# A change to a kernel

A Trainium2 kernel in Tile. Each change is traced through the code before it is run; then its result is given, and at the end why.

## The inputs

From the reference program:

~~~python
D_MODEL = 1024
BATCH = 1
SEQ = 256
DEPTH = 2
DEC_BATCH = 1
DEC_SEQ = 1024
PAST_LEN = 256
GRID_W = 64
N_EVEN = (DEPTH + 1) // 2
N_ODD = DEPTH // 2
EPS = 1e-6
ROPE_BASE = 10000.0
NEG_INF = -1e30
Q_BLOCK = 128
A_HEADS = 16
A_KV_HEADS = 4
A_HEAD_DIM = 64
A_WIDTH = A_HEADS * A_HEAD_DIM
A_KV_WIDTH = A_KV_HEADS * A_HEAD_DIM
WINDOW = 128
BLOCK = 128
B_HEADS = 4
B_HEAD_DIM = 256
B_WIDTH = B_HEADS * B_HEAD_DIM
B_CHUNK = 64
B_CONV = 3
C_HEADS = 16
C_NOPE = 64
C_ROPE = 32
C_VDIM = 64
C_Q_RANK = 384
C_KV_RANK = 256
C_WIDTH = C_HEADS * C_VDIM
AB_SIZES = [A_WIDTH, A_KV_WIDTH, A_KV_WIDTH, A_WIDTH, B_WIDTH, B_WIDTH, B_WIDTH, B_WIDTH, B_WIDTH, 4 * B_HEADS]
AB_IN = sum(AB_SIZES)
AB_SPLITS = [sum(AB_SIZES[:i + 1]) for i in range(len(AB_SIZES) - 1)]
C_SIZES = [C_Q_RANK, C_KV_RANK, C_ROPE, C_WIDTH]
C_IN = sum(C_SIZES)
C_SPLITS = [sum(C_SIZES[:i + 1]) for i in range(len(C_SIZES) - 1)]
kernel_name = "hybrid_dit_swa_mlstm_mla_step"
F32 = jnp.float32
~~~

The reference program's inputs, by name, type and shape:

~~~text
x_prompt: float32 [1, 256, 1024]
x_sample: float32 [1, 1024, 1024]
cache_a_k: float32 [1, 1, 256, 4, 64]
cache_a_v: float32 [1, 1, 256, 4, 64]
state_b_mem: float32 [1, 1, 2, 4, 256, 256]
state_b_norm: float32 [1, 1, 2, 4, 256]
state_b_max: float32 [1, 1, 2, 4]
cache_c_kv: float32 [1, 1, 256, 256]
cache_c_krope: float32 [1, 1, 256, 32]
c: float32 [1, 1024]
c_ctx: float32 [1024]
norm_g: float32 [2, 1024]
w_mod: float32 [2, 1024, 3072]
b_mod: float32 [2, 3072]
w_in_ab: float32 [1, 1024, 7696]
sink_a: float32 [1, 16]
conv_b: float32 [1, 3, 2048]
gate_bias_b: float32 [1, 16]
norm_b: float32 [1, 1024]
w_out_ab: float32 [1, 2048, 1024]
w_in_c: float32 [1, 1024, 1696]
q_norm_c: float32 [1, 384]
w_qb_c: float32 [1, 384, 1536]
kv_norm_c: float32 [1, 256]
w_kvb_c: float32 [1, 256, 2048]
w_out_c: float32 [1, 1024, 1024]
final_norm: float32 [1024]
~~~

## The kernel

This version passes the check below. Parts that the changes do not touch are left out, as marked.

~~~python
import itertools
from contextlib import ExitStack
from functools import partial
import numpy as np
import concourse.bass as bass
import concourse.tile as tile
from concourse import mybir
F32 = mybir.dt.float32
F32R = mybir.dt.float32r
BF16 = mybir.dt.bfloat16
AF = mybir.ActivationFunctionType
ALU = mybir.AluOpType
AX = mybir.AxisListType
PSUM = bass.MemoryType.PSUM
DRAM = bass.MemoryType.DRAM
D = 1024
# ... lines 17 to 20 left out
NT = T // 128
# ... lines 22 to 66 left out
class Kern:
    def __init__(self, tc, I, O, dbg):
        self.tc, self.nc, self.I, self.O, self.dbg = tc, tc.nc, I, O, dbg
# ... lines 70 to 81 left out
    def nm(self, s):
        self.uid += 1
        return f"{s}_{self.uid}"
    def mm(self, out, lhsT, rhs, start, stop):
        return self.nc.tensor.matmul(out, lhsT, rhs, start=start, stop=stop)
# ... lines 87 to 100 left out
    def ps(self):
        return self.bank("mm" if "mm" in self.psum else "S")
# ... lines 103 to 113 left out
def body(tc, I, O, dbg=None, stop_at=None):
    K = Kern(tc, I, O, dbg)
    with ExitStack() as ctx:
        K.const = ctx.enter_context(tc.tile_pool(name="const", bufs=1))
        K.dram = ctx.enter_context(tc.tile_pool(name="dram", bufs=1, space=DRAM))
        K.left = lambda n: tc.alloc_tile_pool(name=n, bufs=1, side="left", reuse_waits="tile")
        K.right = lambda n: tc.alloc_tile_pool(name=n, bufs=1, side="right", reuse_waits="tile")
        K.set_psum(S=6, T=2)
# ... lines 122 to 128 left out
        for use in g:
# ... lines 130 to 133 left out
    for use in waiting:
# ... lines 135 to 151 left out
    K.small = small
    K.ident = small[:, 0, :]
    K.mbf = c.tile([128, 3, 128], BF16, tag="mbf", name="mbf")
# ... lines 155 to 159 left out
    K.vpad = unit[:, 1:5].rearrange("p (a e) -> p a e", a=2)
    K.sel = [unit[:, 1:3], unit[:, 0:2]]
    K.mhalf = c.tile([128, 1], F32, tag="mhalf", name="mhalf")
# ... lines 163 to 165 left out
    K.condT = c.tile([128, 16], F32, tag="condT", name="condT")
# ... lines 167 to 177 left out
    K.gcol = c.tile([128, 16], F32, tag="gcol", name="gcol")
# ... lines 179 to 183 left out
    K.bcol = sp.tile([128, 16], F32, tag="bcol", name="bcol")
# ... lines 185 to 188 left out
    K.modd = [K.t(K.dram, [2, 3 * D], F32, f"modd{l}") for l in range(2)]
    K.A = [None, None]
    K.Bm = [None, None]
# ... lines 192 to 199 left out
def mod_start(K, pool, k, ws):
    nc, l, c = K.nc, 0, K.const
    if k == 0:
        K.A[l], K.Bm[l] = [c.tile([128, 2, 8], F32, tag=f"{n}{l}", name=f"{n}{l}") for n in "AB"]
    ps = K.ps()
    for i in range(2):
        for j in range(KD):
            K.mm(ps[0:2, i * 128:(i + 1) * 128], K.condT[:, j:16:8], ws[i][:, j, :], j == 0, j == KD - 1)
# ... lines 208 to 225 left out
    K.A[l], K.Bm[l] = A, B
def mod_steps(K, p, blocks, ahead, width=512):
    nc = K.nc
    parts = [(l, f, k) for l, f in blocks for k in range(KD)]
    asked = []
    def ask():
        if parts:
            l, f, k = parts.pop(0)
            w = K.t(p, [128, width], F32, "mw", ahead)
            K.dma(w, K.I["w_mod"][l, k * 128:(k + 1) * 128, f:f + width])
            asked.append(w)
    def total(l, f, acc):
        ps = K.ps()
        for cd in range(2):
            K.mm(ps[0:2, 0:width], K.sel[cd], acc[:, cd], cd == 0, cd == 1)
        bm = K.t(p, [2, width], F32, "bmod", 1)
        K.dma(bm, K.I["b_mod"][l:l + 1, f:f + width].to_broadcast([2, width]))
        nc.vector.scalar_tensor_tensor(bm, ps[0:2, 0:width], 0.5, bm, ALU.mult, ALU.add)
        K.dma(K.modd[l][:, f:f + width], bm)
    for _ in range(ahead):
        ask()
    late = None
    for l, f in blocks:
        acc = K.t(p, [128, 2, width], F32, "macc", 2)
        for k in range(KD):
            w = asked.pop(0)
            for cd in range(2):
                c = K.condT[:, cd * KD + k:cd * KD + k + 1]
                if k == 0:
                    nc.vector.tensor_scalar(acc[:, cd], w, c, None, ALU.mult)
                else:
                    nc.vector.scalar_tensor_tensor(acc[:, cd], w, c, acc[:, cd], ALU.mult, ALU.add)
            ask()
            if late and k == 5:
                late()
                late = None
            yield
        late = partial(total, l, f, acc)
    if late:
        late()
class DenseBlock:
    def __init__(self, K, wp, cols, fn, bufs, width, src="w_in_ab"):
        self.K, self.wp, self.cols, self.fn, self.bufs, self.width = K, wp, cols, fn, bufs, width
        self.src, self.w, self.wf, self.when, self.asked = K.I[src][0], [], [], [], 0
    def ask(self):
        K, F, a = self.K, sum(n for _, n in self.cols), 2 * self.asked
# ... lines 272 to 278 left out
    def split(self):
        K, F, wf = self.K, sum(n for _, n in self.cols), self.wf.pop(0)
# ... lines 281 to 291 left out
    def run(self):
        units = self.fn(self.w)
        if self.K.pairs:
            for half in range(2):
                for u in units[0:2]:
                    u.products(half, 2)
                    yield u.cost / 2
            units = units[2:]
        for u in units:
            n = u.cost if self.K.pairs else 2 * u.cost
            for i in range(n):
                u.products(i, n)
                yield u.cost / n
class Unit:
    def __init__(self, K, w, fs, F, h, l, done, across):
        self.K, self.w, self.fs, self.F, self.h, self.l, self.done, self.across = K, w, fs, F, h, l, done, across
        self.n = F if across else h.shape[2]
        self.cost = 2 if self.n == 512 else 1
    def products(self, part, n):
        K = self.K
        if not part:
            self.ps = K.ps()
        for k in range(part * KD // n, (part + 1) * KD // n):
            a, b = [t[:, self.fs:self.fs + self.F] for t in self.w[k]]
            h, l = self.h[:, k, :], self.l[:, k, :]
            for i, (x, y) in enumerate(((h, a), (h, b), (l, a)) if self.across else ((a, h), (a, l), (b, h))):
                K.mm(self.ps[0:128, 0:self.n], x, y, k + i == 0, k == KD - 1 and i == 2)
# ... lines 319 to 327 left out
def weave(main, n, side, total, lag=0):
    spent = 0
    for i in range(n):
        next(main, None)
        while spent * n < (i + 1 - lag) * total:
            spent += next(side, total)
    for _ in side:
        pass
class Dense:
    def __init__(self, blocks):
        self.blocks, self.mods, self.t = blocks, iter(()), -3
    def run(self, *args):
        for _ in self.stream(*args):
            pass
    def stream(self, n, step=0):
        for _ in range(n):
            b = self.blocks.pop(0)
            b.load()
            if self.blocks:
                self.blocks[0].load()
            for cost in b.run():
                self.t += cost if step else 0
                while step and self.t >= step:
                    next(self.mods, None)
                    self.t -= step
                yield cost
    def units(self, n):
        for _ in range(n):
            b = self.blocks.pop(0)
            b.load()
            yield from b.run()
# ... lines 359 to 380 left out
def gate_row(K, p, l, cd, tag="gate"):
# ... lines 382 to 423 left out
def norm_x(K, pool, x, bufs=5):
# ... lines 425 to 439 left out
def rope(K, pool, ps, P, tok0, N, tab, rot, eng=None):
# ... lines 441 to 448 left out
def split_out(K, pool, src, P, N, scale, dh, dl, eng=None):
# ... lines 450 to 475 left out
def split_to(K, pool, src, P, N, scale, dh, dl, l=None):
# ... lines 477 to 497 left out
def silu2_out(K, pool, ps, N, dst, tag="sz_th"):
    nc = K.nc
    th = K.sc(pool, [128, 512], F32, tag)[:, 0:N]
    nc.scalar.activation(th, ps[:, 0:N], AF.Tanh, scale=0.5)
    nc.vector.scalar_tensor_tensor(th, th, 1.0, ps[:, 0:N], ALU.add, ALU.mult)
    K.later(lambda: K.dma(dst, th if len(dst.shape) == 2 else th.rearrange("p (c t) -> p c t", t=128)))
def layer_ab(K):
    nc, I = K.nc, K.I
    left, right = K.left, K.right
    d = K.d = {}
    dram = lambda shape, dt, n: K.t(K.dram, shape, dt, n)
    d["vhl"] = dram([12, 128, 4, 128], F32R, "vhl")
    d["kh"], d["kl"] = [[dram([128, 1536], F32R, f"k{s}{j}") for j in range(2)] for s in "hl"]
    d["qh"], d["ql"] = [[dram([256, T], F32R, f"q{s}{g}") for g in range(4)] for s in "hl"]
    d["sza"] = [dram([256, T], F32, f"sza{g}") for g in range(4)]
    d["aT"] = [dram([KD, 128, 128], F32, f"aT{t}") for t in range(NT)]
    d["bT"] = [dram([KD, 128, 128], F32, f"bT{t}") for t in range(NT)]
    d["in"] = [dram([NT, 128, 1028], F32, f"in{h}") for h in range(4)]
    d["st"] = [dram([NT, 128, 1024], F32, f"st{h}") for h in range(4)]
    d["sd"] = [dram([NT, 128, 256], F32R, f"sd{h}") for h in range(4)]
    d["g"] = dram([4, NT, 2, 3, 128], F32, "grow")
    K.hTh, K.hTl = [], []
    hp = right("hT0")
    for ci, (t0, N) in enumerate(CHUNKS):
        K.hTh.append(hp.tile([128, KD, N], F32R, tag=f"hh{ci}", name=f"hTh{ci}"))
        K.hTl.append(hp.tile([128, KD, N], F32R, tag=f"hl{ci}", name=f"hTl{ci}"))
    wp = K.wp = right("w0")
    sp = left("start")
    setup_cond(K, sp)
    def load_x(tt):
        x = K.t(sp, [128, D], F32, "xin", 6)
        K.dma(x, x_src(K, tt))
        ss = K.t(sp, [128, 1], F32, "xss", 4)
        jk = K.t(sp, [128, D], BF16, "xjk", 1)
        nc.scalar.activation(jk, x, AF.Square, accum_out=ss)
        r = rstd_of(K, sp, ss, D, EPS, "xr")
        nc.vector.tensor_scalar(x, x, r[:, 0:1], None, ALU.mult)
        return x
    gt = K.const.tile([128, NT, 16], F32, tag="gt", name="gt")
    mods = [(0, 2 * D + f) for f in range(0, D, 512)] + [(1, f) for f in range(0, 2 * D, 512)]
    blocks = [DenseBlock(K, wp, [(O_VA, 256), (O_G, 16)], partial(a_values, K, gt), 6, 272)]
    dense = Dense(blocks)
    xT = [sp.tile([128, KD, N], F32, tag=f"xT{ci}", name=f"xT{ci}") for ci, (_, N) in enumerate(CHUNKS)]
    done, ready, late = [], [], []
    def start_x(tt):
        x = load_x(tt)
        ci, i = chunk_of(tt)
        def rest():
            xT_tile(K, x, xT[ci][:, :, i * 128:(i + 1) * 128])
            if i == CHUNKS[ci][1] // 128 - 1:
                ready.append(ci)
                for j in done:
                    xT_mod(K, 0, ci, j, xT[ci][:, j, :])
        return rest
    def start_mod(k):
        ws = mod_load(K, sp, k)
        fin = mod_start(K, sp, k, ws)
        def rest():
            fin()
            done.append(k)
            for ci in ready:
                xT_mod(K, 0, ci, k, xT[ci][:, k, :])
        return rest
    xs, ks = iter(range(NT)), iter(range(KD))
    for n, a in enumerate("mxmxmxmxmxmxmxmxxx"):
        late.append(start_x(next(xs)) if a == "x" else start_mod(next(ks)))
        if n == 12:
            blocks[0].load()
        if len(late) > 2:
            late.pop(0)()
    for f in late:
        f()
    sp.release()
    gp = left("gates")
    tp = right("scr")
    K.ring = tp
    K.cvp = right("conv")
    for h in range(4):
        blocks += b_proj(K, wp, tp, h)
    blocks.append(DenseBlock(K, wp, [(O_KA, 256)], partial(a_keys, K), 6, 272))
    for g in range(4):
        blocks += a_proj(K, wp, g)
    mp = left("mod")
    dense.mods = mod_steps(K, mp, mods, 4)
    K.tp = gtp = left("gtmp")
    dense.run(1, 1)
    weave(gates(K, gp, gtp, gt), 5, dense.stream(1, 1), 10)
    dense.run(3, 1)
    for _ in dense.mods:
        pass
    mod_cols(K, 1, mp)
    gtp.release()
    mp.release()
    K.tp = tp
    K.y1 = [K.t(K.dram, [128, D], F32, f"y1_{t}") for t in range(NT)]
    K.y2 = [K.t(K.dram, [128, D], F32, f"y2_{t}") for t in range(NT)]
    w = I["w_out_ab"][0]
    opened = []
    def release():
        for pool in (K.rpool, tp, wp, hp):
            pool.release()
        K.ring = None
        p = right("wo1")
        opened.append(p)
        wt = load_wout(K, p, w, [8, 9, 10, 11, 12, 13, 14, 15, 0, 1])
        gate = gate_rows(K, p, 0)
        steps = out_steps(K, p, Attention.ORDER, wt, lambda tt: gate[0 if tt < 8 else 1], lambda tt: x_src(K, tt),
                          lambda tt: ((d["bT"][tt], 0, 5), (d["bT"][tt], 5, 8, d["aT"][tt], 0, 2)), lambda tt: K.y1[tt])
        next(steps)
        return steps
    K.set_psum(S=3, mm=3, T=2)
    bp = left("mls")
    K.flow = Flow()
    with K.tc.manual_schedule():
        K.pairs = True
        beside_memory(K, bp, dense, 24, 240)
        K.pairs, K.spread = False, True
        bp.release()
        gp.release()
        K.set_psum(D=2, mm=3, V=1)
        ap = left("att")
        a_sinks(K, ap)
        steps = beside_attention(K, ap, dense, release)
    K.flow = None
    ap.release()
    K.set_psum(S=5, T=3)
    p = left("wo2")
    wt = load_wout(K, p, w, range(2, 8))
    for _ in steps:
        pass
    opened.pop().release()
    hp = K.hp1 = right("hT1")
    K.hTh, K.hTl = [], []
    for ci, (t0, N) in enumerate(CHUNKS):
        K.hTh.append(hp.tile([128, KD, N], F32R, tag=f"hh{ci}", name=f"h1Th{ci}"))
        K.hTl.append(hp.tile([128, KD, N], F32R, tag=f"hl{ci}", name=f"h1Tl{ci}"))
    wp = K.w1 = right("w1")
    sp = right("cst")
    K.cblocks = c_blocks(K)
    K.cblocks[0].load()
    xst = []
    for tt in range(NT):
        if tt in (0, 8):
            gate = gate_row(K, p, 0, tt // 8)
        y = out_tile(K, p, [(d["aT"][tt], 2, 5), (d["aT"][tt], 5, 8)], wt, gate, K.y1[tt], 3)
        K.dma(K.y2[tt], y)
        xst.append(norm_x(K, sp, y, 4))
        ci, i = chunk_of(tt)
        if i == CHUNKS[ci][1] // 128 - 1:
            hT_chunk(K, 1, ci, xst, sp)
            xst = []
    sp.release()
    p.release()
def load_wout(K, p, src, ks):
    nc = K.nc
    K.wbufs = 2 * len(ks) + (1 if len(ks) == 6 else 2)
    out = []
    def split(i, wf, half=None):
        wh, wl, wf = [t if half is None else t[:, half * 512:half * 512 + 512] for t in (*out[i], wf)]
        nc.scalar.copy(wh, wf)
        (nc.gpsimd if K.flow or i % 3 else nc.vector).tensor_sub(wl, wf, wh.bitcast(F32))
    def begin(i, wf):
        out.append([K.t(p, [128, D], F32R, "w", K.wbufs) for _ in range(2)])
        if K.flow:
            split(i, wf, 0)
            K.later(partial(split, i, wf, 1))
        else:
            split(i, wf)
    for i, k in enumerate(ks):
        wf = K.t(p, [128, D], F32, "w", K.wbufs)
        def ask(i=i, k=k, wf=wf):
# ... lines 669 to 672 left out
def out_tile(K, p, srcs, wt, gate, res, nk, each=None, xb=1, fast=False):
# ... lines 674 to 692 left out
    for n in range(2):
        sl = slice(n * 512, (n + 1) * 512)
        ps = K.ps()
        for i, ((ah, al), (wh, wl)) in enumerate(zip(parts, wt)):
            K.mm(ps, ah, wh[:, sl], i == 0, False)
            K.mm(ps, ah, wl[:, sl], False, False)
            K.mm(ps, al, wh[:, sl], False, i == last)
# ... lines 700 to 704 left out
def a_values(K, gt, wt):
    nc, I, d, tp = K.nc, K.I, K.d, K.tp
    def done(tt, ps):
        blk = tt if tt < 8 else tt + 2
        vsplit_out(K, tp, ps[:, 0:256], 4, d["vhl"][blk])
        nc.vector.tensor_copy(gt[:, tt, :], ps[:, 256:272])
# ... lines 711 to 720 left out
    nc, I, d, tp = K.nc, K.I, K.d, K.tp
# ... lines 722 to 758 left out
    K.sink = ap.tile([128, 16], F32, tag="sink", name="sink")
# ... lines 760 to 763 left out
        split_to(K, K.tp, ps, 128, N, None, dh, dl, l=K.sc(K.tp, [128, 512], F32R, "so_l"))
# ... lines 765 to 775 left out
class Attention:
# ... lines 777 to 779 left out
        self.K, self.ap = K, ap
# ... lines 781 to 784 left out
        self.use, self.score, self.ask = {}, {}, {}
# ... lines 786 to 797 left out
        at = lambda tick, f: self.ask.setdefault(tick, []).append(f)
# ... lines 799 to 818 left out
    def run(self, pump, extra):
        K, flow = self.K, self.K.flow
        for i in range(self.end + 5):
            flow.now += 1
            pump(flow.now)
            for f in self.ask.get(i, ()):
                f()
            if i - 2 in self.score:
                G, h = self.score[i - 2]
                if h % 2:
                    G.normal(h // 2)
            if i - 1 in self.score:
                G, h = self.score[i - 1]
                G.peak(h)
            if i in self.use:
                G, k = self.use[i]
                G.turn(k)
                G.split(k)
            if i - 1 in self.use:
                G, k = self.use[i - 1]
                if k:
                    G.weighted(k)
                if k == len(G.kbs) - 1:
                    G.out()
            if i - 1 in self.score:
                G, h = self.score[i - 1]
                G.exp(h)
            flow.step()
            extra(i)
            if i - 1 in self.use:
                G, k = self.use[i - 1]
                if not k:
                    G.weighted(k)
            if i in self.score:
                G, h = self.score[i]
                G.scores(h)
class Group:
    def __init__(self, A, g, b):
        self.A, self.g, self.b = A, g, b
        if b < 8:
            self.k0, self.k1 = max(0, (b - 1) * 128), min(1024, (b + 2) * 128)
            c = 8 + 2 * (g % 2)
            self.kbs = [*range(self.k0 // 128, self.k1 // 128), c, c + 1]
        else:
            self.k0 = self.k1 = 0
            c = 12
            self.kbs = [12, 13]
        self.c0, self.off = c * 128, 512 - (self.k1 - self.k0)
# ... lines 867 to 869 left out
        K, d, g, b = self.A.K, self.A.K.d, self.g, self.b
# ... lines 871 to 874 left out
        K, d, g, b = self.A.K, self.A.K.d, self.g, self.b
        self.sz = K.t(self.A.ap, [128, 2, 128], F32, "att_z", 2)
        K.dma(self.sz, d["sza"][g][:, b * 128:(b + 1) * 128].rearrange("(j p) t -> p j t", p=128))
    def scores(self, h):
        K, (kh, kl), b, off, c0 = self.A.K, self.A.kk, self.b, self.off, self.c0
        S = self.D[h] = K.t(K.psum["D"], [128, 1024], F32, "D")
        q = self.q[:, h, :]
        if b < 8:
            K.mm(S[:, off:512], q, kh[:, self.k0:self.k1], True, False)
            K.mm(S[:, off:512], q, kl[:, self.k0:self.k1], False, False)
            if b > 0:
                K.mm(S[:, off:off + 128], K.mbf[:, 0, :], K.mbf[:, 1, :], False, b == 7)
            if b < 7:
                K.mm(S[:, 384:512], K.mbf[:, 0, :], K.mbf[:, 2, :], False, True)
        K.mm(S[:, 512:768], q, kh[:, c0:c0 + 256], True, False)
        K.mm(S[:, 512:768], q, kl[:, c0:c0 + 256], False, True)
    def peak(self, h):
        K, ap, S = self.A.K, self.A.ap, self.D[h]
        if h % 2 == 0:
            P = K.t(ap, [128, 2, 648], F32, "att_p", 5) if self.b < 8 else K.t(ap, [128, 2, 264], F32, "att_pp", 2)
# ... lines 895 to 904 left out
    def normal(self, pr):
        P, _, den = self.P[pr]
# ... lines 907 to 911 left out
    def turn(self, k):
        K, o = self.A.K, k * 128
        self.T = K.bank("mm")
# ... lines 915 to 917 left out
        K, ap = self.A.K, self.A.ap
# ... lines 919 to 922 left out
    def weighted(self, k):
        K, kb = self.A.K, self.kbs[k]
# ... lines 925 to 927 left out
        K.mm(self.av, self.A.V[:, kb, :], ph, k == 0, False)
        K.mm(self.av, self.A.V[:, kb, :], pl, False, k == len(self.kbs) - 1)
    def out(self):
        K, nc, sz = self.A.K, self.A.K.nc, self.sz
# ... lines 932 to 941 left out
def beside_attention(K, ap, dense, release):
    A = Attention(K, ap)
    units, spent, steps, left = dense.units(1), 0, None, 160
# ... lines 945 to 955 left out
    A.run(dense.pump, extra)
    K.flow.drain()
    return steps
def out_steps(K, p, tts, wt, gate, res, srcs, dst, nk=5):
# ... lines 960 to 998 left out
    for i in range(len(T)):
        ps = [None, None]
        for n, k in [(n, k) for n in range(2) for k in range(2 * nk)]:
# ... lines 1002 to 1006 left out
            K.mm(ps[n], h, wh[:, sl], k == 0, False)
            K.mm(ps[n], h, wl[:, sl], False, False)
            K.mm(ps[n], l, wh[:, sl], False, k == 2 * nk - 1)
# ... lines 1010 to 1014 left out
def gates(K, pp, gp, gt):
    nc, I = K.nc, K.I
    cw = gp.tile([48, 128], F32, tag="cwr", name="cwr")
    K.dma(cw, I["conv_b"][0].rearrange("j (k p) -> (j k) p", p=128))
    K.cw = pp.tile([128, 3, 16], F32, tag="cw", name="cw")
# ... lines 1020 to 1024 left out
    nb = gp.tile([8, 128], F32, tag="nbr", name="nbr")
    K.dma(nb, I["norm_b"].rearrange("a (k p) -> (a k) p", p=128))
    K.nb = pp.tile([128, 8], F32, tag="nb", name="nb")
# ... lines 1028 to 1030 left out
    n0 = gp.tile([16, 128], F32, tag="n0r", name="n0r")
    K.dma(n0, I["state_b_norm"][0, 0].rearrange("d h (j p) -> (d h j) p", p=128))
    K.n0 = pp.tile([128, 2, 4, 2, 2], F32, tag="n0", name="n0")
    K.n1 = pp.tile([128, 2, 4, 2], F32, tag="n1", name="n1")
# ... lines 1035 to 1038 left out
    gb = gp.tile([128, 16], F32, tag="gb", name="gb")
    K.dma(gb, I["gate_bias_b"].to_broadcast([128, 16]))
    nc.vector.tensor_add(gt, gt, gb.unsqueeze(1).to_broadcast([128, NT, 16]))
    x = gp.tile([128, NT, 2, 4], F32, tag="gx", name="gx")
    e = gp.tile([128, NT, 2, 4], F32, tag="ge", name="ge")
    z = gp.tile([128, NT, 2, 4], F32, tag="gz", name="gz")
    z2 = gp.tile([128, NT, 2, 4], F32, tag="gz2", name="gz2")
    s = gp.tile([128, NT, 2, 4], F32, tag="gs", name="gs")
    gv = gt.rearrange("p t (a b c) -> p t a b c", a=2, b=2)
    GI = gp.tile([128, NT, 36], F32, tag="GI", name="GI")
# ... lines 1049 to 1067 left out
    GF = gp.tile([128, NT, 36], F32, tag="GF", name="GF")
# ... lines 1069 to 1071 left out
    LI = gp.tile([36, T], F32, tag="LI", name="LI")
    LF = gp.tile([36, T], F32, tag="LF", name="LF")
# ... lines 1074 to 1080 left out
    rst = gp.tile([36, T], F32, tag="rst", name="rst")
    K.dma(rst, I["k_rst"][0:36, :])
    m0 = gp.tile([36, 1], F32, tag="m0", name="m0")
# ... lines 1084 to 1086 left out
    B = gp.tile([36, T], F32, tag="gB", name="gB")
    M = gp.tile([36, T], F32, tag="gM", name="gM")
# ... lines 1089 to 1102 left out
    mp = gp.tile([36, NT], F32, tag="mp", name="mp")
    mn = gp.tile([36, NT], F32, tag="mn", name="mn")
    bl = gp.tile([36, NT], F32, tag="bl", name="bl")
    for X in (mp, mn, bl):
# ... lines 1107 to 1113 left out
    nc.vector.tensor_copy(mp[f, 1:8], mn[f, 0:7])
    nc.vector.tensor_copy(mp[f, 0:1], m0[f, :])
    nc.vector.tensor_copy(mp[f, 9:10], mn[f, 8:9])
    nc.vector.tensor_copy(mp[b, 0:7], mn[b, 1:8])
    nc.vector.tensor_copy(mp[b, 7:8], m0[b, :])
    nc.vector.tensor_copy(mp[b, 8:9], mn[b, 9:10])
# ... lines 1120 to 1125 left out
    nc.vector.tensor_add(r3(wi), r3(u), bc(mp))
    nc.scalar.activation(wi, wi, AF.Exp)
    dl = gp.tile([36, NT], F32, tag="dl", name="dl")
# ... lines 1129 to 1131 left out
    nc.vector.tensor_add(dl, dl, mp)
# ... lines 1133 to 1142 left out
    K.w0 = pp.tile([128, 2, 4, NT], F32, tag="w0b", name="w0b")
# ... lines 1144 to 1147 left out
    K.cols = []
# ... lines 1149 to 1218 left out
class Visit:
# ... lines 1220 to 1225 left out
    def __init__(self, K, bp, h, st, kept, c, dr, sample, first, last, other, turn=False):
        self.K, self.bp, self.h, self.st, self.kept = K, bp, h, st, kept
# ... lines 1228 to 1234 left out
        K, d, h, c, dr = self.K, self.K.d, self.h, self.c, self.dr
# ... lines 1236 to 1259 left out
        K, I, h, dr = self.K, self.K.I, self.h, self.dr
# ... lines 1261 to 1277 left out
        K, nc = self.K, self.K.nc
# ... lines 1279 to 1283 left out
        K, nc = self.K, self.K.nc
# ... lines 1285 to 1289 left out
    def scores(self):
        if self.other:
# ... lines 1292 to 1295 left out
            for j in range(2):
                K.mm(self.S[:, 256:384], kT[:, j, :], qT[:, j, :], j == 0, j == 1)
# ... lines 1298 to 1300 left out
        K, nc, c, um = self.K, self.K.nc, self.c, self.um
# ... lines 1302 to 1321 left out
        K, nc = self.K, self.K.nc
# ... lines 1323 to 1334 left out
    def products(self):
        K = self.K
# ... lines 1337 to 1340 left out
        K.mm(out, sh, vh, True, False)
        K.mm(out, sh, vl, False, False)
        K.mm(out, sl, vh, False, self.zero)
        if not self.zero:
            for j in range(2):
                K.mm(out, self.qh[:, j, :], self.Ch[:, j, :], False, False)
                K.mm(out, self.qh[:, j, :], self.Cl[:, j, :], False, False)
                K.mm(out, self.ql[:, j, :], self.Ch[:, j, :], False, j == 1)
        if self.renew:
            self.dC = [K.psS()[:, 0:258] for _ in range(2)]
            for j, o in enumerate(self.dC):
                s = slice(j * 128, (j + 1) * 128)
                K.mm(o, self.kh[:, s], vh, True, False)
                K.mm(o, self.kh[:, s], vl, False, False)
                K.mm(o, self.kl[:, s], vh, False, True)
    def update(self):
        K, nc, c = self.K, self.K.nc, self.c
# ... lines 1358 to 1368 left out
        K, nc, out = self.K, self.K.nc, self.H
# ... lines 1370 to 1436 left out
def beside_memory(K, bp, dense, n, total):
    vs = [v for h in range(4) for v in visits(K, bp, h)]
    flow = K.flow
    units, spent = dense.units(n), 0
    lead = -min(o for o, _ in Visit.STEPS)
    slots = lead + 2 * len(vs) + max(o for o, _ in Visit.STEPS)
    for s in range(slots):
# ... lines 1444 to 1451 left out
        dense.pump(s)
# ... lines 1453 to 1509 left out
def split_sb(K, src, h, l, scale=None):
# ... lines 1511 to 1517 left out
def layer_c(K):
    nc, I, d = K.nc, K.I, K.dc
    left, right = K.left, K.right
    cu = K.cu = left("cu")
    K.szp = right("szp")
# ... lines 1523 to 1525 left out
    K.kvb = cu.tile([128, 256], F32, tag="kvb", name="kvb")
    K.dma(K.kvb, I["kv_norm_c"].to_broadcast([128, 256]))
    K.rtab = cu.tile([128, 2, TS], F32, tag="rtabc", name="rtabc")
    K.cc = cu.tile([128, 2, 288], F32, tag="cc", name="cc")
    K.u = [cu.tile([128, 672], F32, tag=f"u{t}", name=f"u{t}") for t in range(NT)]
    dense = Dense(K.cblocks)
# ... lines 1532 to 1534 left out
    dense.run(1)
# ... lines 1536 to 1540 left out
    dense.run(2)
# ... lines 1542 to 1544 left out
    dense.mods = mod_steps(K, cu, [(1, 2 * D + f) for f in range(0, D, 256)], 4, 256)
    dense.run(3, 0.8)
    for _ in dense.mods:
        pass
# ... lines 1549 to 1552 left out
    cq = [[lp.tile([128, 3, N], F32R, tag=f"cq{s}{c}", name=f"cq{s}{c}") for c, (_, N) in enumerate(CHUNKS)]
# ... lines 1554 to 1602 left out
    K.set_psum(S=3, T=3, V=1, mm=1)
# ... lines 1604 to 1632 left out
    K.ps = K.psS
# ... lines 1634 to 1637 left out
class Mla:
    SLOTS = ((3, 4, 5), (0, 1, 2), (3, 5, 0), (4, 6, 1), (0, 2, 4), (3, 5, 1), (4, 6, 3), (0, 2, 1))
    def __init__(self, K, wp, cq, ckv):
        self.K, self.wp, self.cq, self.ckv = K, wp, cq, ckv
        self.w, self.KV, self.Q, self.queue = {}, [], [], []
        self.wv = {}
        self.use, self.ahead, self.tail = self.uses(), 0, None
    def add_set(self, pool):
        K, kr, n = self.K, self.K.dc["kr"], len(self.KV)
# ... lines 1647 to 1655 left out
        tiles = []
# ... lines 1657 to 1660 left out
    def add_queries(self, pool):
        K = self.K
        for c, (_, N) in enumerate(CHUNKS):
# ... lines 1664 to 1667 left out
            self.Q.append(t)
    def weights(self, p):
        K, wp, nc = self.K, self.wp, self.K.nc
# ... lines 1671 to 1682 left out
        K, wp, nc = self.K, self.wp, self.K.nc
        vv = [K.t(wp, [128, 2, 4, 64], F32R, f"wv{s}", 1) for s in "hl"]
        for i in range(2):
            wk = K.t(wp, [128, 2, 2, 2, 64], F32, "wk", 1)
            o = q * 512 + i * 256
            K.dma(wk, K.I["w_kvb_c"][0, :, o:o + 256].rearrange("(k p) (h a c) -> p k h a c", p=128, h=2, a=2))
            h, l = [t[:, :, 2 * i:2 * i + 2] for t in vv]
            nc.scalar.copy(h, wk[:, :, :, 1])
            nc.gpsimd.tensor_sub(l, wk[:, :, :, 1], h.bitcast(F32))
        self.wv[q] = [t.rearrange("p k h c -> p k (h c)") for t in vv]
    def products(self, out, st, mv, kt):
        for k in range(kt):
            for i, (a, b) in enumerate(((0, 0), (0, 1), (1, 0))):
                self.K.mm(out, st[a][:, k, :], mv[b][:, k, :], k + i == 0, k == kt - 1 and i == 2)
    def spread(self, ps, dst, cols):
        for par in range(2):
            r = slice(par * 64, par * 64 + 64)
            split_sb(self.K, ps[r], *[t[r, cols] for t in dst[par]])
    def keys(self, p, c):
        ps = self.K.ps()
        self.products(ps, self.w[p][1], [t[c] for t in self.ckv], 2)
        self.spread(ps, self.KV[p % 2], slice(c * 512, (c + 1) * 512))
    def values(self, q, c, i):
        K = self.K
        ps = K.ps()
        for j in range(2):
            s = slice((2 * i + j) * 128, (2 * i + j + 1) * 128)
            self.products(ps[:, j * 256:(j + 1) * 256], [t[c][:, :, s] for t in self.ckv], self.wv[q], 2)
        src = ps.rearrange("p (j g h d) -> p j g h d", j=2, g=2, h=2)
        for g in range(2):
            v = self.V[2 * q + g, c][:, 2 * i:2 * i + 2]
            split_sb(K, src[:, :, g], v[:, :, :, 0, :], v[:, :, :, 1, :])
    def queries(self, p, ci):
        K, (t0, N) = self.K, CHUNKS[ci]
        ps = K.ps()
        self.products(ps[:, 0:N], self.w[p][0], [t[ci] for t in self.cq], 3)
        self.spread(ps[:, 0:N], self.Q[ci], slice(0, N))
        for par, r in ((0, 64), (1, 32)):
            h = (2 * p + par) % 4 * 32
            for s in range(2):
                K.dma(self.Q[ci][par][s][r:r + 32, :], K.dc["qr"][s][p // 2][h:h + 32, t0:t0 + N])
    def fill(self, p):
        q = (p + 1) // 2
        f = [(0, partial(self.queries, p, 1)), (2, partial(self.queries, p, 2)), (4, partial(self.weights, p + 1))]
        if p % 2:
            f += [(8, partial(self.weights_v, q))]
            f += [(14 + 4 * i, partial(self.values, q, i // 2, i % 2)) for i in range(4)]
        elif p:
            f += [(7 + i, partial(self.values, q, 2, i)) for i in range(2)]
        f += [(12 + 6 * c, partial(self.keys, p + 1, c)) for c in range(3)]
        return sorted(f + [(33, partial(self.queries, p + 1, 0))], key=lambda x: x[0])
    def pair(self, p, fill):
        n = 0
        for _ in self.scores(p):
            self.ahead += 1
            if self.ahead > 6 and self.use_step():
                next(self.use)
            while fill and fill[0][0] <= n:
                fill.pop(0)[1]()
            n += 1
    def finish(self):
        while self.use_step():
            next(self.use)
        self.tail()
    def use_step(self):
        if next(self.use) == "empty":
            return False
        self.ahead -= 1
        return True
    def scores(self, p):
        K, nc, ap, keys = self.K, self.K.nc, self.ap, self.KV[p % 2]
        for t0, par in ((t0, par) for t0 in range(0, T, 256) for par in range(2)):
            sample = t0 < TS
            ci = t0 // 512
            rows = slice(0, 128 if par else 96)
            Q, KK = [t[rows] for t in self.Q[ci][par]], [t[rows] for t in keys[par]]
            P = {}
            mx = K.t(ap, [128, 2, 3], F32, "cmx", 3)
            den = K.t(ap, [128, 2, 3], F32, "cden", 3)
            def part(bank, bo, b, k0, n):
                q0 = t0 - CHUNKS[ci][0] + b * 128
                qs = slice(q0, q0 + 128)
                o = bank[:, bo:bo + n]
                K.mm(o, Q[0][:, qs], KK[0][:, k0:k0 + n], True, False)
                K.mm(o, Q[0][:, qs], KK[1][:, k0:k0 + n], False, False)
                K.mm(o, Q[1][:, qs], KK[0][:, k0:k0 + n], False, True)
                return o
            def finish(b):
                st = K.t(ap, [128, 8], F32, "cst", 4)
                nm, wt, dw, rd = st[:, 0:1], st[:, 1:4], st[:, 4:7], st[:, 7:8]
                if sample:
                    nc.vector.tensor_reduce(nm, mx[:, b, :], AX.X, ALU.min)
                    nc.scalar.activation(wt, mx[:, b, :], AF.Exp, bias=nm, scale=-1.0)
                    nc.gpsimd.tensor_mul(dw, den[:, b, :], wt)
                    nc.vector.reduce_sum(rd, dw, axis=AX.X)
                    nc.vector.reciprocal(rd, rd)
                    for c in range(3):
                        pv = P[b, c]
                        nc.gpsimd.tensor_scalar(pv, pv, wt[:, c:c + 1], rd, ALU.mult, ALU.mult)
                else:
                    nc.vector.reciprocal(rd, den[:, b, 0:1])
                    nc.gpsimd.tensor_scalar(P[b, 0], P[b, 0], rd, 1.0, ALU.mult, ALU.mult)
            def both(k0, c):
                S = K.psS()
                t = K.t(ap, [128, 512], F32, "cPc", 4)
                for b in range(2):
                    part(S, b * 256, b, k0, 256)
                nc.vector.tensor_reduce(mx[:, :, c], S.rearrange("p (b k) -> p b k", b=2), AX.X, ALU.max, negate=True)
                for b in range(2):
                    P[b, c] = t[:, b * 256:(b + 1) * 256]
                    nc.scalar.activation(P[b, c], S[:, b * 256:(b + 1) * 256], AF.Exp,
                                         bias=mx[:, b, c:c + 1], accum_out=den[:, b, c:c + 1])
            def one(b, c):
                S = K.psS()
                part(S, 0, b, c * 512, 512)
                nc.vector.tensor_reduce(mx[:, b, c:c + 1], S, AX.X, ALU.max, negate=True)
                P[b, c] = K.t(ap, [128, 512], F32, "cP" + "ab"[c], 4)
                nc.scalar.activation(P[b, c], S, AF.Exp, bias=mx[:, b, c:c + 1],
                                     accum_out=den[:, b, c:c + 1])
            if sample:
                one(0, 0)
                yield
                one(0, 1)
                yield
                both(1024, 2)
                finish(0)
                yield
                one(1, 0)
                yield
                one(1, 1)
                finish(1)
            else:
                both(1280, 0)
                finish(0)
                finish(1)
            self.queue.append((p, par, t0, P))
            yield
    def uses(self):
        K, nc = self.K, self.K.nc
        pending = None
        o = sz = None
        while True:
            if not self.queue:
                yield "empty"
                continue
            p, par, t0, P = self.queue.pop(0)
            ap = self.ap
            if not par:
                o = K.t(ap, [128, 256], F32, "co", 1)
                sz = K.t(ap, [128, 256], F32, "csz", 2)
                K.dma(sz, K.dc["sz"][p][:, t0:t0 + 256])
            kb0, nk = (0, 10) if t0 < TS else (10, 2)
            av = K.psV()
            for i in range(0, nk, 2):
                T_ = K.psT()
                for k in range(2):
                    for b in range(2):
                        s = slice((i + k) % 4 * 128, ((i + k) % 4 + 1) * 128)
                        K.tr(T_[:, k * 256 + b * 128:k * 256 + (b + 1) * 128], P[b, i // 4][:, s])
                ph = K.t(ap, [128, 512], F32R, "cph", 3)
                pl = K.t(ap, [128, 512], F32R, "cpl", 3)
                nc.scalar.copy(ph, T_)
                nc.vector.tensor_sub(pl, T_, ph.bitcast(F32))
                yield "T"
                if pending:
                    pending()
                def pending(i=i, ph=ph, pl=pl, av=av, p=p, par=par, t0=t0, kb0=kb0, nk=nk, o=o, sz=sz):
                    for k in range(2):
                        sl = slice(k * 256, (k + 1) * 256)
                        v = self.V[p, (kb0 + i) // 4][:, (kb0 + i + k) % 4, par].rearrange("p a d -> p (a d)")
                        K.mm(av[:, 0:256], v, ph[:, sl], i + k == 0, False)
                        K.mm(av[:, 0:256], v, pl[:, sl], False, i + k == nk - 1)
# ... lines 1855 to 1871 left out
def kernel(**inputs):
# ... lines 1873 to 1875 left out
    arrays, I, O = {}, {}, {}
# ... lines 1877 to 1880 left out
        I[n] = nc.dram_tensor(f"in_{n}", a.shape, mybir.dt.from_np(a.dtype), kind="ExternalInput").ap()
# ... lines 1882 to 1886 left out
    return tuple(r.results[0][f"out_{n}"] for n, _ in _OUTS)
~~~

## The check

Each version is built for the chip and then run in the instruction-level simulator with its race detector on. The run must end, and the outputs must be finite and agree with the reference within bounds. A version can fail by a data race, a semaphore race, a deadlock, NaN or inf, wrong values, a read of memory that it has not written, or a refusal by the build. The simulator fills memory that was never written with NaN and refuses most reads of bytes that still belong to an earlier tile. Tile gives a tile its slot at its first write; tiles of one tag take their slots in the order in which the code first writes them, while other ready work may be reordered; a deadlock over slots is found when the kernel is built.

## Change 1, to the kernel above

~~~diff
--- before.py
+++ after.py
@@ -1765,7 +1765,8 @@
                 o = bank[:, bo:bo + n]
                 K.mm(o, Q[0][:, qs], KK[0][:, k0:k0 + n], True, False)
                 K.mm(o, Q[0][:, qs], KK[1][:, k0:k0 + n], False, False)
-                K.mm(o, Q[1][:, qs], KK[0][:, k0:k0 + n], False, True)
+                for r in range(0, 96, 32):
+                    K.mm(o, Q[1][r:r + 32, qs], KK[0][r:r + 32, k0:k0 + n], False, r == 64)
                 return o
             def finish(b):
                 st = K.t(ap, [128, 8], F32, "cst", 4)
~~~

### Trace

1. The single hunk is in `part`, inside `Mla.scores`.
   - Removed: one matmul, `K.mm(o, Q[1][:, qs], KK[0][:, k0:k0 + n], False, True)`.
   - Added: three matmuls over `r = 0, 32, 64`, each with 32 contraction rows, `Q[1][r:r + 32, qs]` against `KK[0][r:r + 32, ...]`. Start is False and stop is true at `r == 64`.
   - Touched: the PSUM bank behind `S = K.psS()`, the low query tile and the high key tile. No pool tag or explicit semaphore changes.

2. Shapes and bounds. `rows = slice(0, 128 if par else 96)`, so `Q[1]` has 96 partitions for par 0 and 128 for par 1. The slices 0:32, 32:64 and 64:96 are inside both. In `one(0, 0)`, `k0 = 0` and `n = 512`, so both operands have 32 partitions, with 128 stationary columns and 512 moving columns. The output is [128, 512] fp32, 2 KiB, exactly one bank. In `both(1024, 2)`, the two parts take columns 0:256 and 256:512 of one bank. Start partitions 0, 32 and 64 match on both operands and are legal row positions.

3. Is any newly addressed byte unwritten? The removed matmul read `Q[1][:, qs]` and `KK[0]` over all of `rows`, and the first two matmuls still read `KK[0]` whole. The new slices are a subset of bytes read before, and no writer has moved. No new unwritten read follows.

4. Do the flags keep the sum? The first matmul starts with True, the second has False, and the three new ones have False. Only the first clears written-bits, so each piece should add to the bank. In `both`, b = 1 starts another group in other columns of the same bank after b = 0 has ended, and its start clears bits but not data. b = 0 needs no further add. The grouping arithmetic closes.

5. Do the three pieces cover the removed contraction? For par 0, rows 0 to 95 are exactly 96, so yes. For par 1, `rows` is 128 and partitions 96 to 127 are omitted. `spread` writes par 1 data to `r = slice(64, 128)`, and `queries` copies rope to rows 32 to 63. Hence half of the 64 non-rope dimensions lose their low-query times high-key correction. The term is a rounding residual of an F32R split, while the large products stay in the first two matmuls. Numerical loss is real, but whether it exceeds the bounds cannot be computed from the printed lines.

6. What orders the new writes? Trace par 0, t0 = 0, `one(0, 0)`. The first two products contract over partitions 0 to 95. Then come `r = 0` in row group 0, `r = 32` in row group 1, and `r = 64` in row group 2. All three have the same destination `o`: the same 512 columns, 128 partitions and single bank. The Trainium skill's PSUM page states that different row tiles may not access one bank at the same time, that software must separate them, and that doing otherwise raises a collision or silently bad sums.

7. Could the TensorE queue supply the separation? The Trainium skill's TensorE page gives packed row tiles a start spacing of about 4 ns, with program-ordered starts and ends. For N = 512, streaming takes 512 / 2.4, about 213 ns, so `r = 0` is still writing when `r = 32` starts and both overlap `r = 64`. Ordered completion is not exclusion. No line in the loop waits between pieces: `K.mm` returns a bare `nc.tensor.matmul`. Tile leaves two TensorE instructions on one bank to queue order, which is not enough across row tiles of one tiling mode. The suspicion stands.

8. Do other trips escape? A middle trip, t0 = 512, par = 1, repeats row groups 0, 1, 2 into one bank with n = 512. The last, t0 = 1024, par = 1, runs `both(1280, 0)` with n = 256 for each b, still about 107 ns of streaming per piece. Every call of `part` therefore holds the pattern. Readers on other engines, `tensor_reduce` and the Exp activation, depend on `S` and are ordered after its writers; they neither cause nor cure it.

9. Ranking. The same-bank writes by three row tiles occur at the first score block and do not depend on scheduling by other engines. The missing rows for par 1 arise later, and affect only a correction term. Legality, bounds and flags closed. The forecast is that the race check stops this version on a PSUM bank conflict between unordered row-tile matmuls, before values are compared.

Verdict before the run: it fails with a data race (chance of passing: 7 in 100).

### Result

The version failed with a data race.

~~~text
PsumBankConflict: PSUM bank conflict (core 0): PE WRITE(S_4753_22871) and the earlier PE WRITE(S_4753_22871) both use PSUM bank 0, partitions 0-31, and nothing orders them: the earlier instruction is PE instruction #11261 and engine PE is only synchronized with PE instructions through #11237. PSUM collision: two Tensor Engine matmuls from different row tiles (stationary operands at SBUF partitions 0 and 32, tiling mode 32x128) write the same PSUM bank quadrant (partitions 0-127 and 0-127) without ordering. The PE array runs different row tiles of one tiling mode concurrently; on trn2 this is NRT error 1004 (PSUM_COLLISION) at 4 or more fp32 columns per matmul and silently wrong sums at 1-2 columns.
Prior Instruction I-22874 :  PE Matmult out=[dt.float32@S_4753_22871_set:[[512, 128], [1, 512]]] in=[dt.float32r@cK000_22274_set:[[1536, 32], [1, 512]], dt.float32r@cQ001_22668_set:[[512, 32], [1, 128]]] start_tensor_calc=False stop_tensor_calc=False tile_size=(32, 128) tile_position=(0, 0) 
Current Instruction I-22875 :  PE Matmult out=[dt.float32@S_4753_22871_set:[[512, 128], [1, 512]]] in=[dt.float32r@cK000_22274_set+49152:[[1536, 32], [1, 512]], dt.float32r@cQ001_22668_set+16384:[[512, 32], [1, 128]]] start_tensor_calc=False stop_tensor_calc=False tile_size=(32, 128) tile_position=(32, 0)  update:S[PE_49]+=4
~~~

## Trying a fix

Steps 6 and 7 found this: I-22874, PE instruction #11261 at tile_position=(0, 0), and I-22875 at (32, 0) both write bank 0 in mode 32x128. No mode may place two row tiles in `o`; unequal pieces supply that and also restore step 5's rows 96 to 127.

~~~diff
--- before.py
+++ after.py
@@ -1766,6 +1766,7 @@
                 K.mm(o, Q[0][:, qs], KK[0][:, k0:k0 + n], True, False)
                 K.mm(o, Q[0][:, qs], KK[1][:, k0:k0 + n], False, False)
-                for r in range(0, 96, 32):
-                    K.mm(o, Q[1][r:r + 32, qs], KK[0][r:r + 32, k0:k0 + n], False, r == 64)
+                end = 128 if par else 96
+                for r0, r1 in ((0, end - 32), (end - 32, end)):
+                    K.mm(o, Q[1][r0:r1, qs], KK[0][r0:r1, k0:k0 + n], False, r1 == end)
                 return o
             def finish(b):
~~~

Par 0 uses rows 0:64 and 64:96, modes of 64 and 32 rows; par 1 uses 0:96, likely in the full mode, and 96:128. Within one bank each mode keeps one row position, and every contraction row is covered. Slots and PSUM totals stay unchanged. The remaining risk is that the race check also demands order between row tiles of different modes; the message names only one mode, so a pass is likely. Chance of passing: 82 in 100.

The patched version passed the check.

The run confirms that the check accepts the unequal pieces. They remove the fault that the message names, two row tiles of one tiling mode in `o`, and they restore rows 96 to 127. Between the two pieces, which are of different modes, there is still no wait: the message and the page's measurement concern row tiles of one mode, and the patched version was not run on a chip. The split into equal 32-row pieces is given up. "Within one bank each mode keeps one row position" holds only within one `S` tile: a reused bank can hold `64:96` for par 0 and later `96:128` for par 1, with the readers of `S` ordering the two.

## Why change 1 failed

The rule comes from the PSUM page of the Trainium skill and from the message: two row tiles of one tiling mode may not write one bank quadrant at the same time, and software must keep them apart. Before the change, every product in `part` contracted 96 or 128 partitions from partition 0, so no separate row tiles shared the bank. A chip would be harmed: at 256 or 512 columns the page and the message both give error 1004.

The trace in hindsight. The forecast was right. Steps 6 and 7 decided it. Step 3 is false in one detail: it says that the first two matmuls still read `KK[0]` whole, but the second reads `KK[1]`, so only the first reads `KK[0]` whole. Its conclusion stands, since the removed matmul read `Q[1]` and `KK[0]` whole and the new slices are a subset. Step 5 found a second fault: for par 1 the loop stops at row 95, dropping 32 of the 64 non-rope dimensions from the correction product. The patched version does not have it, since its two pieces cover all of `rows`; whether the loss alone would break the bounds is not run. The result confirms step 7: Tile added no wait between the pieces. The overlap times in step 7 rest on the page's figures, not on a run.

To carry over. When a contraction is split into slices at different start partitions, check whether pieces of one tiling mode write one PSUM bank quadrant with nothing but queue order between them. TensorE queue order keeps accumulation into a bank safe within one row tile, but not between row tiles of one mode. Check also that the pieces cover every row of the contraction.
